# A change to a kernel

A Trainium2 kernel in Tile. Each change is traced through the code before it is run; then its result is given, and at the end why.

## The inputs

From the reference program:

~~~python
D_MODEL = 1024
BATCH = 1
SEQ = 1024
DEPTH = 1
HEAD_DIM = 64
FOX_HEADS = 8
FOX_WIDTH = FOX_HEADS * HEAD_DIM
DIFF_HEADS = 4
DIFF_QK_DIM = 64
DIFF_V_DIM = 2 * DIFF_QK_DIM
DIFF_WIDTH = DIFF_HEADS * DIFF_V_DIM
MIX_WIDTH = FOX_WIDTH + DIFF_WIDTH
D_FF = ((8 * D_MODEL + 767) // 768) * 256
BLOCK_Q = 128
EPS = 1e-6
NEG_INF = -1e30
SPLIT_SIZES = (
    FOX_WIDTH,
    FOX_WIDTH,
    FOX_WIDTH,
    FOX_HEADS,
    2 * DIFF_HEADS * DIFF_QK_DIM,
    2 * DIFF_HEADS * DIFF_QK_DIM,
    DIFF_WIDTH,
)
IN_WIDTH = sum(SPLIT_SIZES)
MIX_WIDTH_2 = D_MODEL
POOL_WIDTH = MIX_WIDTH_2 // 2
POOL_WINDOWS = (2, 4, 8, 16)
N_POOL_GROUPS = len(POOL_WINDOWS)
POOL_GROUP = POOL_WIDTH // N_POOL_GROUPS
NA_WIDTH = MIX_WIDTH_2 - POOL_WIDTH
NA_HEAD_DIM = 64
NA_HEADS = NA_WIDTH // NA_HEAD_DIM
GRID_W = 64
WIN_ROWS = 8
WIN_COLS = 16
COL_BLOCK = 16
COL_BAND = 2 * WIN_COLS
N_COL_BLOCKS = GRID_W // COL_BLOCK
D_FF_2 = 4 * D_MODEL
IN_WIDTH_2 = POOL_WIDTH + 3 * NA_WIDTH
def setup_inputs(seed=0):
    out = dict(first_inputs(seed))
    for name, value in second_inputs(seed + 1).items():
        if name != "x":
            out[name + "_2"] = value
    return out
def setup_inputs(seed=0):
    import zlib
    import numpy as np
    out = dict(_drawn_inputs(seed))
    spreads = {}
    factors = {'lambda_k1': 3.017,
     'lambda_q2': 3.182,
     'diff_norm_g': 4.685,
     'ffn_norm_g': 4.048,
     'norm_mix_g_2': 4.786,
     'norm_mlp_g_2': 3.349,
     'final_g_2': 2.875}
    for name, (base, spread) in spreads.items():
        noise = np.random.default_rng([zlib.crc32(name.encode()), seed]).standard_normal(out[name].shape)
        drawn = base * np.exp(spread * noise) if base else spread * noise
        out[name] = __import__('jax').numpy.asarray(drawn.astype(out[name].dtype))
    for name, factor in factors.items():
        out[name] = (out[name] * factor).astype(out[name].dtype)
    return out
~~~

## The kernel

This version passes the check below. Parts that the changes do not touch are left out, as marked.

~~~python
from contextlib import ExitStack
import numpy as np
import concourse.bass as bass
import concourse.tile as tile
from concourse import mybir
from concourse.masks import make_identity
from concourse._compat import with_exitstack
F32 = mybir.dt.float32
F32R = mybir.dt.float32r
AF = mybir.ActivationFunctionType
ALU = mybir.AluOpType
PSUM = bass.MemoryType.PSUM
DRAM = bass.MemoryType.DRAM
P = 128
NT = 8
NK = 8
S = 1024
EPS = 1e-6
NEG = -1e30
LAM_INIT = 0.2
BIG = 3.0e38
LAG = 2
# ... lines 23 to 27 left out
def f32(ap):
    return ap.bitcast(F32)
class Weights:
    def __init__(self, k, raw_pool, depth):
        self.k, self.raw_pool, self.depth = k, raw_pool, depth
        self.todo, self.loaded = [], []
        self.pool_low = False
    def add(self, aps):
        self.todo += aps
    def prefetch(self, depth=None):
        while self.todo and len(self.loaded) < (depth or self.depth):
            ap = self.todo.pop(0)
            n = ap.shape[-1]
            raw = self.raw_pool.tile([P, 2112], F32, tag="raw", name="raw")
            self.k.nc.sync.dma_start(raw[:, :n], ap)
            self.loaded.append((raw, n))
    def raw_piece(self):
        self.prefetch(1)
        raw, n = self.loaded.pop(0)
        self.prefetch()
        return raw[:, :n]
    def ring(self, *pools):
        self.slots = [p for p, n in pools for _ in range(n)]
    def get(self):
        self.prefetch(1)
        raw, n = self.loaded.pop(0)
        out, m = [], n // 2
        for k in range(2):
            pool = self.slots.pop(0)
            self.slots.append(pool)
            h = pool.tile([P, max(m, 1024)], F32R, tag="wh", name="wh")
            l = pool.tile([P, max(m, 1024)], F32R, tag="wl", name="wl")
            self.k.split(h[:, :m], l[:, :m], raw[:, k * m:(k + 1) * m], self.pool_low)
            out.append((h[:, :m], l[:, :m]))
        self.prefetch()
        return out
class Kern:
    def __init__(self, tc, ctx, a):
        self.tc, self.nc, self.a = tc, tc.nc, a
        nc = self.nc
        self.const = ctx.enter_context(tc.tile_pool(name="const", bufs=1))
        self.raw = ctx.enter_context(tc.tile_pool(name="rawp", bufs=2))
        self.sm = ctx.enter_context(tc.tile_pool(name="small", bufs=8))
        self.ps = ctx.enter_context(tc.tile_pool(name="ps", bufs=4, space=PSUM))
        self.dram = ctx.enter_context(tc.tile_pool(name="scr", bufs=1, space=DRAM))
        self.ident = self.const.tile([P, P], F32, name="ident")
        make_identity(nc, self.ident)
        self.mhalf = self.const.tile([P, 1], F32, name="mhalf")
        nc.vector.memset(self.mhalf, -0.5)
        self.w = Weights(self, self.raw, 2)
    def one(self):
        return self.ps.tile([P, 512], F32, tag="one", name="one", bufs=8)
    def stat(self, n=1):
        return self.sm.tile([P, n], F32, tag=f"st{n}", name="st")
    def split(self, h, l, src, pool=False):
        self.nc.scalar.activation(h, src, AF.Copy)
        (self.nc.gpsimd if pool else self.nc.vector).tensor_tensor(l, src, f32(h), ALU.subtract)
    def rstd(self, ss, width, pool=False):
        v = self.stat()
        (self.nc.gpsimd if pool else self.nc.vector).tensor_scalar(v, ss, 1.0 / width, EPS, ALU.mult, ALU.add)
        r = self.stat()
        self.nc.gpsimd.tensor_tensor(r, v, self.mhalf, ALU.pow)
        return r
    def rms(self, y, x, g, out=None, width=1024):
        ss = self.stat()
        self.nc.scalar.activation(y, x, AF.Square, accum_out=ss)
        r = self.rstd(ss, width)
        self.nc.vector.scalar_tensor_tensor(y if out is None else out, x, r, g, ALU.mult, ALU.mult)
    def gain(self, pool, i, name):
        g = pool.tile([P, 1024], F32, tag=name, name=name, bufs=1)
        self.nc.sync.dma_start(g, self.a["gains"][i:i + 1, :].partition_broadcast(P))
        return g
    def to_act(self, y, t):
        nc = self.nc
        actH, actL = self.act
        for b in range(2):
            ps = self.one()
            for j in range(4):
                k = 4 * b + j
                nc.tensor.transpose(ps[:, j * P:(j + 1) * P], y[:, k * P:(k + 1) * P], self.ident)
            v = ps.rearrange("p (k t) -> p k t", t=P)
            self.split(actH[:, 4 * b:4 * b + 4, t * P:(t + 1) * P],
                       actL[:, 4 * b:4 * b + 4, t * P:(t + 1) * P], v)
    def act_tiles(self, pool):
        aH = pool.tile([P, NK, S], F32R, name="actH")
        aL = pool.tile([P, NK, S], F32R, name="actL")
        self.act = (aH, aL)
        return aH, aL
    def proj_T(self, ps, w, cols, half, part=None):
        aH, aL = self.act
        n = 0
        for j in range(2):
            wH, wL = (y.rearrange("p (k c) -> p k c", k=4) for y in w[j])
            for w_, ac in ((wH, aH), (wH, aL), (wL, aH)):
                for k in range(4):
                    if part is None or n // 8 == part:
                        self.nc.tensor.matmul(ps, lhsT=w_[:, k, cols:cols + P],
                                              rhs=ac[:, 4 * j + k, half * 512:half * 512 + 512],
                                              start=(n == 0), stop=(n == 23))
                    n += 1
    def proj_tok(self, ps, w, t):
        aH, aL = self.act
        n = 0
        for j in range(2):
            wH, wL = (y.rearrange("p (k c) -> p k c", k=4) for y in w[j])
            for w_, ac in ((wH, aH), (wL, aH), (wH, aL)):
                for k in range(4):
                    self.nc.tensor.matmul(ps, lhsT=ac[:, 4 * j + k, t * P:(t + 1) * P], rhs=w_[:, k, :],
                                          start=(n == 0), stop=(n == 23))
                    n += 1
# ... lines 138 to 157 left out
        def one():
            nonlocal fd, nf
            g, c = fill.pop(0)
            g()
            fd += c
            nf += 1
# ... lines 164 to 199 left out
    def load_qk(self, pool, qd, kd, hd, bufs):
        nc = self.nc
        qh = pool.tile([P, S], F32R, tag="qh", name="qh", bufs=bufs)
        ql = pool.tile([P, S], F32R, tag="ql", name="ql", bufs=bufs)
        khl = pool.tile([P, S], F32R, tag="khl", name="khl", bufs=bufs)
        e = slice(hd * 64, (hd + 1) * 64)
        for j in range(2):
            h = slice(j * 64, (j + 1) * 64)
            nc.sync.dma_start(f32(khl)[h], kd[j, e])
            nc.sync.dma_start(f32(qh)[h], qd[0, e])
            nc.sync.dma_start(f32(ql)[h], qd[1, e])
        return qh, ql, khl
    def load_v(self, pool, vd, c0, n):
        nc = self.nc
        out = []
        kts = 1024 // n
        for j in range(NT // kts):
            v = pool.tile([P, 1024], F32R, tag="v", name="v", bufs=4)
            v = v.rearrange("p (t c) -> p t c", c=n)
            nc.sync.dma_start(f32(v), vd[:, j * kts:(j + 1) * kts, c0:c0 + n])
            out += [v[:, k, :] for k in range(kts)]
        return out
    def transposes(self, pool, pair, g):
        nc = self.nc
        out = []
        for m in range(g + 1):
# ... lines 226 to 233 left out
            ph = pool.tile([P, 512], F32R, tag="pth", name="pth", bufs=4)
            pl = pool.tile([P, 512], F32R, tag="ptl", name="ptl", bufs=4)
# ... lines 236 to 238 left out
    def head_out(self, pool, dst, ps, odd, n, view=None):
        nc = self.nc
        lo, hi = (64, 0) if odd else (0, 64)
        tmp = pool.tile([P, n], F32, tag="htmp", name="htmp", bufs=1)
        nc.scalar.activation(tmp[lo:lo + 64, :], ps[hi:hi + 64, :n], AF.Copy)
        a, b = ps[lo:lo + 64, :n], tmp[lo:lo + 64, :]
        if view:
            a, b = view(a), view(b)
        nc.vector.tensor_tensor(dst, a, b, ALU.add)
    def evac_qk(self, pool, ps, scale):
        nc = self.nc
        h = pool.tile([P, 512], F32R, tag="sh", name="sh")
        l = pool.tile([P, 512], F32R, tag="sl", name="sl")
        nc.scalar.activation(h, ps, AF.Copy, scale=scale)
        nc.vector.scalar_tensor_tensor(l, ps, scale, f32(h), ALU.mult, ALU.subtract)
        return h, l
    def norm_load(self, pool, gi):
        nc = self.nc
        xt, ys = [None] * NT, [None] * NT
        def load(t):
            xt[t] = pool.tile([P, S], F32, tag="e", name="xt", bufs=6)
            nc.sync.dma_start(xt[t], self.a["x"][t * P:(t + 1) * P, :])
        load(0)
        g = pool.tile([P, S], F32, tag="bias", name="gmix")
        nc.sync.dma_start(g, self.a["gains"][gi:gi + 1, :].partition_broadcast(P))
        load(1)
        load(2)
        self.w.prefetch(1)
        def norm(t):
            if t + 3 < NT:
                load(t + 3)
            ys[t] = pool.tile([P, S], F32, tag="b", name="y")
            self.rms(ys[t], xt[t], g)
        return norm, lambda t: self.to_act(ys[t], t)
    def block1_mix(self, enter_x):
        nc, tc, a = self.nc, self.tc, self.a
        mxd = [self.dram.tile([P, S], F32, name=f"mx{i}") for i in range(8)]
        vd = [self.dram.tile([P, NT, 512], F32, name=f"vd{i}") for i in range(4)]
        qd = [self.dram.tile([2, P, S], F32, name=f"q{i}") for i in range(8)]
        kd = [self.dram.tile([2, P, S], F32, name=f"k{i}") for i in range(8)]
        cd = self.dram.tile([8, S], F32, name="cd")
# ... lines 280 to 283 left out
        at_ctx = tc.tile_pool(name="att", bufs=2)
        at = at_ctx.__enter__()
        cT = at.tile([P, NT, 8], F32, name="cT", bufs=1)
        lam = at.tile([P, 1], F32, name="lam", bufs=1)
        tri = at.tile([P, P], F32, name="tri", bufs=1)
        gd = at.tile([P, P], F32, name="gd", bufs=1)
        at2_ctx = tc.tile_pool(name="att2", bufs=2)
        with tc.tile_pool(name="act", bufs=1, side="right") as apool, \
                tc.tile_pool(name="w1", bufs=2, side="right") as wp, \
                tc.tile_pool(name="stage", bufs=2, side="right") as st:
            self.act_tiles(apool)
            with tc.tile_pool(name="w1b", bufs=2, side="right") as wpb:
                self.w.ring((wp, 2), (wpb, 2))
                self.w.depth, self.w.pool_low = 1, True
                norm, trans = self.norm_load(at, 0)
                self.w.pool_low = False
                for t in range(NT):
                    norm(t)
                    if t == 1:
                        w = self.w.get()
                self.w.depth, self.w.pool_low = 2, True
                lf = at.tile([P, NT, 8], F32, name="lf", bufs=1)
                for t in range(NT + LAG):
                    if t < NT:
                        trans(t)
                    if t == 5:
                        w1 = self.w.get()
                        self.w.pool_low = False
                    if t >= LAG:
                        self.proj_v(st, w, vd, 0, t - LAG, lf)
                nc.sync.dma_start(tri, a["tri"])
                nc.sync.dma_start(gd, a["gd"][0:1, :].partition_broadcast(P))
                nc.vector.tensor_scalar(gd, gd, 1.0 - LAM_INIT, None, ALU.mult)
                self.lambda_(at, lam)
                for t in range(NT):
                    self.proj_v(st, w1, vd, 1, t, lf)
                    if t == 1:
                        finish = self.forget(at, lf, cT, cd)
                    if t == 3:
                        w = self.w.get()
# ... lines 324 to 330 left out
            at2 = at2_ctx.__enter__()
            self.w.ring((wp, 2))
            fill, done = [], {("f", 0): 0, ("f", 1): 0}
            for kind, i in self.FILL:
# ... lines 335 to 341 left out
            fox = lambda i: self.fox_pair(at, at2, i, qd[i], kd[i], vd, cd, cT, tri, mxd[i], done["f", i])
            diff = lambda h: self.diff_head(at, at2, h, qd[4 + h], kd[4 + h], vd, gd, lam, mxd[4 + h], done["d", h])
            units = fox(0) + fox(1) + diff(0) + fox(2) + diff(1) + fox(3) + diff(2) + diff(3)
            steps = self.pipeline(units)
# ... lines 346 to 354 left out
    FILL = (("v", 2), ("d", 0), ("f", 2), ("d", 1), ("f", 3), ("v", 3), ("d", 2), ("d", 3))
    def proj_v(self, st, w, vd, pc, t, lf=None):
# ... lines 357 to 360 left out
        vt = st.tile([P, 512], F32R, tag="sh", name="vt")
# ... lines 362 to 370 left out
        if pc == 0:
            nc.vector.tensor_copy(lf[:, t, :], ps[:, 256:264])
    def proj_v_all(self, st, vd, pc):
        w = []
        def f(t):
            if t == 0:
                w.append(self.w.get())
            self.proj_v(st, w[0], vd, pc, t)
        return [(lambda t=t: f(t), 2.6) for t in range(NT)]
    def proj_qk(self, st, qd, kd, i, w=None):
        nc = self.nc
        state = {"w": w}
        def f(qi, half, part):
            if state["w"] is None:
                state["w"] = self.w.get()
            if part == 0:
                state["ps"] = self.one()
            ps = state["ps"]
            self.proj_T(ps, state["w"], qi * P, half, part)
            if part == 2:
                hl = self.evac_qk(st, ps, 0.125 if qi == 0 else 1.0)
                for x in range(2):
                    nc.sync.dma_start((qd, kd)[qi][i][x, :, half * 512:(half + 1) * 512], f32(hl[x]))
        return [(lambda q=q, h=h, p=p: f(q, h, p), 1.73) for q in range(2) for h in range(2) for p in range(3)]
    def lambda_(self, vp, lam):
        nc, a = self.nc, self.a
        lv_ = vp.tile([P, 256], F32, tag="htmp", name="lv", bufs=1)
        lv = lv_.rearrange("p (a b) -> p a b", a=4)
        nc.sync.dma_start(lv_, a["lams"][0:1, :].partition_broadcast(P))
        prod = vp.tile([P, 64], F32, tag="dt1", name="lprod", bufs=1)
# ... lines 401 to 410 left out
    def forget(self, at, lfT, cT, cd):
        nc, a = self.nc, self.a
        mk = lambda nm: at.tile([8, S], F32, tag="e", name=nm, bufs=6)
        lf = mk("lf")
# ... lines 415 to 419 left out
        b = at.tile([8, 1], F32, tag="bf", name="bf", bufs=1)
# ... lines 421 to 438 left out
        def finish():
            ps = self.one()
            for t in range(NT):
                nc.tensor.transpose(ps[:, t * 8:t * 8 + 8], u[:, t * P:(t + 1) * P], self.ident[:8, :8])
            nc.vector.tensor_copy(cT.rearrange("p t h -> p (t h)"), ps[:, :64])
        return finish
    GROUPS = (2, 0, 3, 1)
    @staticmethod
    def pipeline(units, lags=(2, 3, 4)):
        out = []
        n = len(units)
        get = lambda k, j: units[k][j] if 0 <= k < n and len(units[k]) > j else []
        for k in range(-2, n + 5):
            out += get(k + 2, 4)
            s1, s2, s3, s4 = get(k, 0), *(get(k - d, j + 1) for j, d in enumerate(lags))
            h = (len(s1) + 1) // 2
            out += s1[:h] + s2 + s3[:1] + s1[h:] + s4 + s3[1:]
        return out
    def fox_pair(self, at, at2, i, qd, kd, vd, cd, cT, tri, mxd, need):
# ... lines 458 to 460 left out
        def load(hd):
            h = 2 * i + hd
            nc_row = at.tile([P, S], F32, tag="bias", name="negc")
            nc.sync.dma_start(nc_row, cd[h:h + 1, :].partition_broadcast(P))
            st[hd] = self.load_qk(at2, qd, kd, hd, 3) + (self.load_v(at2, vd[i // 2], (h % 4) * P, P), nc_row)
        def scores(u, hd, g, q):
            if u["first"] and hd == 0 and q == 0:
                st["mix"] = at2.tile([P, S], F32, tag="mix", name="mix", bufs=1)
# ... lines 469 to 473 left out
            b = at.tile([P, S], F32, tag="b", name="b")
# ... lines 475 to 477 left out
            e = at.tile([P, S], F32, tag="e", name="e", bufs=6)
# ... lines 479 to 499 left out
                def trans(u=u, g=g):
                    u["pts"] = self.transposes(at2, u["e"], g)
# ... lines 502 to 507 left out
    def diff_head(self, at, at2, h, qd, kd, vd, gd, lam, mxd, need):
# ... lines 509 to 511 left out
        def load():
            st["al"] = at.tile([P, S], F32, tag="bias", name="alibi")
            nc.sync.dma_start(st["al"], self.a["alibi"][:, h, :])
            st["qk"] = [self.load_qk(at2, qd, kd, c, 3) for c in range(2)]
            st["v"] = self.load_v(at2, vd[2 + h // 2], (h % 2) * 256, 256)
        def scores(u, g, q, c):
            if u["first"] and q == 0 and c == 0:
                st["mix"] = at2.tile([P, S], F32, tag="mix", name="mix", bufs=1)
# ... lines 520 to 524 left out
            if c == 0:
                e = at.tile([P, S], F32, tag="e", name="e", bufs=6)
            else:
                e = at.tile([P, S], F32, tag="b", name="e1")
# ... lines 529 to 532 left out
            else:
                e0 = u["e"][q][:, :nk]
                nc.gpsimd.tensor_scalar(e[:, :nk], e[:, :nk], r, lam, ALU.mult, ALU.mult)
                nc.gpsimd.tensor_scalar(e0, e0, u["r"], 1.0, ALU.mult, ALU.mult)
                nc.gpsimd.tensor_tensor(e0, e0, e[:, :nk], ALU.subtract)
        def values(u, g, q):
# ... lines 539 to 547 left out
            t1 = at.tile([P, P], F32, tag="dt1", name="dt1", bufs=1)
            t2 = at.tile([P, P], F32, tag="dt2", name="dt2", bufs=4)
# ... lines 550 to 556 left out
        def turn(u, g):
            tp = self.one()
            for q in range(2):
                nc.tensor.transpose(tp[:, q * P:(q + 1) * P], u["o"][q], self.ident)
            nc.scalar.activation(st["mix"][:, 2 * g * P:(2 * g + 2) * P], tp[:, :256], AF.Copy)
            if g == self.GROUPS[-1]:
                nc.sync.dma_start(mxd, st["mix"])
        for g in self.GROUPS:
            u = {"e": [], "o": [], "first": g == self.GROUPS[0]}
            def trans(u=u, g=g):
                u["pts"] = self.transposes(at2, u["e"], g)
# ... lines 568 to 572 left out
                          [(load, 0.0, need)] if u["first"] else []))
        return units
    def mix_raw(self, mxd, c):
        m = self.raw.tile([P, 2112], F32, tag="raw", name="mixin")
        m = m[:, :2048].rearrange("p (k t) -> p k t", k=2)
        for kk in range(2):
            self.nc.sync.dma_start(m[:, kk, :], mxd[2 * c + kk])
        return m
    def mix_load(self, mxd, c, m=None):
        if m is None:
            m = self.mix_raw(mxd, c)
        mh, ml = self.ahal()
        for kk in range(2):
            self.split(mh[:, kk, :], ml[:, kk, :], m[:, kk, :])
        return mh, ml
    def mix_ops(self, mxd, c):
        return self.mix_load(mxd, c) + (self.w.get(),)
    def w_out(self, x, mxd, cs):
        ops = {}
        def f(c, t):
            if t == 0:
                ops[c] = self.mix_ops(mxd, c)
            self.down(x, [ops[c]], t)
        return [(lambda c=c, t=t: f(c, t), 2.6) for c in cs for t in range(NT)]
    def w_out_early(self, x, mxd, cs, ops, mix0):
        def f(c, t):
            if c == cs[0] and t == 0:
                ops[c] = self.mix_load(mxd, c, m=mix0) + (self.w.get(),)
            elif t == 0:
                ops[c] += (self.w.get(),)
            if c == cs[0]:
                self.nc.sync.dma_start(x[t], self.a["x"][t * P:(t + 1) * P, :])
            if t == 4 and c + 1 not in ops and c != cs[-1]:
                ops[c + 1] = self.mix_load(mxd, c + 1)
            self.down(x, [ops[c]], t)
        return [(lambda c=c, t=t: f(c, t), 2.6) for c in cs for t in range(NT)]
    def ahal(self):
        return (self.ap.tile([P, 2, S], F32R, tag="ah", name="ah"),
                self.ap.tile([P, 2, S], F32R, tag="al", name="al"))
    AHEAD = 4
    def opened(self, es, name, bufs, side="left"):
        return es.enter_context(self.tc.tile_pool(name=name, bufs=bufs, side=side, reuse_waits="tile"))
    def sub(self, out, a, b, pool=True):
        (self.nc.gpsimd if pool else self.nc.vector).tensor_tensor(out, a, b, ALU.subtract)
    def add(self, out, a, b, pool=True):
        (self.nc.gpsimd if pool else self.nc.vector).tensor_tensor(out, a, b, ALU.add)
    def prod(self, ps, pairs, first, last=True):
        n, total = 0, 3 * len(pairs)
        for which in range(3):
            for ah, al, bh, bl in pairs:
                l, r = ((ah, bh), (ah, bl), (al, bh))[which]
                self.nc.tensor.matmul(ps, lhsT=l, rhs=r, start=(first and n == 0), stop=(n == total - 1),
                                      skip_group_check=True)
                n += 1
    def norm_tile(self, pool, x, t, gs, bufs):
        y = pool.tile([P, S], F32, tag="y", name="y", bufs=bufs)
        for g in gs[:-1]:
            self.rms(y, x[t], g, out=x[t])
        self.rms(y, x[t], gs[-1])
        return y
    def last_tile(self, pool, x, right, left, g, final):
        nc = self.nc
        y = pool.tile([P, S], F32, tag="y", name="y", bufs=4)
        v = None
        for c, f in ((512, right), (0, left)):
            f()
            xs = x[:, c:c + 512]
# ... lines 640 to 647 left out
        r = self.stat()
        nc.gpsimd.tensor_tensor(r, v, self.mhalf, ALU.pow)
        nc.scalar.activation(y[:, 512:], x[:, 512:], AF.Copy, scale=r)
        nc.vector.scalar_tensor_tensor(y[:, :512], x[:, :512], r, g[:, :512], ALU.mult, ALU.mult)
        for c, eng in ((0, nc.sync), (512, nc.scalar)):
            eng.dma_start(final[:, c:c + 512], y[:, c:c + 512])
    def turn_split(self, src, name, j):
        ps = self.one()
        for k in range(4):
            self.nc.tensor.transpose(ps[:, k * P:(k + 1) * P], src[:, k * P:(k + 1) * P], self.ident)
        h, l = self.acts[name]
        self.split(h[:, :, j * P:(j + 1) * P], l[:, :, j * P:(j + 1) * P], ps.rearrange("p (k t) -> p k t", t=P))
    def load_raw(self, src):
        t = self.raw.tile([P, 2112], F32, tag="raw", name="raw")[:, :src.shape[-1]]
        self.nc.sync.dma_start(t, src)
        return t
    def w_split(self, u, name, src, pool=False):
        h = self.wr.tile([P, 512], F32R, tag="wh", name="wh", bufs=8)
        l = self.wr.tile([P, 512], F32R, tag="wl", name="wl", bufs=8)
        self.split(h, l, src, pool)
        u[name] = (h, l)
    def w_sums(self, u, raw, pool):
        q = [raw[:, k * 512:(k + 1) * 512] for k in range(4)]
        s3 = pool.tile([P, 512], F32, tag="tq", name="s3", bufs=2)
        self.sub(s3, q[0], q[2])
        self.add(q[2], q[2], q[3])
        self.sub(q[0], q[2], q[0])
        self.sub(q[1], q[1], q[0])
        u["src"] = {"s2": q[0], "s1": q[2], "s3": s3, "a22": q[3], "s4": q[1]}
    def w_rest(self, u, *names):
        for n in names:
            self.w_split(u, n, u["src"][n])
    def wide(self, ps, u, w, act, first):
        (wh, wl), (bh, bl) = u[w], self.acts[act]
        self.prod(ps, [(wh[:, k * P:(k + 1) * P], wl[:, k * P:(k + 1) * P], bh[:, k, :], bl[:, k, :])
                       for k in range(4)], first)
    def wide_users(self, misc, md, n, gated, late):
        nc = self.nc
        where = [(c, p) for c, np_ in enumerate(self.chunks(n)) for p in range(np_)]
        def users(k):
            f = {}
            c, p = where[k]
            def new(q):
                f[q] = misc.tile([P, 512], F32, tag="y", name="f", bufs=6)
                return f[q]
            def store(q):
                late.append(lambda t=f[q]: nc.sync.dma_start(md[c][:, (0, 2, 1, 3)[q], p, :], t))
            def combine(dst, ps, other, neg):
                if neg:
                    nc.vector.tensor_tensor(dst, other, ps, ALU.subtract)
                else:
                    nc.vector.tensor_tensor(dst, ps, other, ALU.add)
            def gate(q, ps, other, neg=False):
                d = new(q)
                if other is not None:
                    combine(d, ps, other, neg)
                    ps = d
                nc.scalar.activation(d, ps, AF.Silu)
            def up(q, ps, other, neg=False):
                if other is None:
                    nc.vector.tensor_tensor(f[q], ps, f[q], ALU.mult)
                else:
                    t = misc.tile([P, 512], F32, tag="tq", name="cu", bufs=2)
                    combine(t, ps, other, neg)
                    nc.vector.tensor_tensor(f[q], t, f[q], ALU.mult)
                store(q)
            def relu(q, ps, other, neg=False):
                d = new(q)
                if other is not None:
                    combine(d, ps, other, neg)
                    ps = d
                nc.scalar.activation(d, ps, AF.Relu)
                nc.scalar.activation(d, d, AF.Square)
                store(q)
# ... lines 722 to 724 left out
    def chunks(n):
        return [min(4, n - k) for k in range(0, n, 4)]
    def ffn(self, x, xd, mxd, wo, close_w, gi, n, gated, wts, wd, md, finish):
        nc, tc = self.nc, self.tc
        E = mybir.EngineType
        L = self.AHEAD
        mixin = self.mix_raw(mxd, 3)
        wraw = self.load_raw(wo)
        close_w()
# ... lines 734 to 736 left out
        slot = lambda: op.tile([P, 4, 512], F32R, tag="o", name="o")
        two = lambda tag: (aB.tile([P, 4, 512], F32R, tag=tag + "h", name=tag + "h"),
                           aB.tile([P, 4, 512], F32R, tag=tag + "l", name=tag + "l"))
# ... lines 740 to 753 left out
        def stores(keep):
            while len(late) > keep:
                late.pop(0)()
        users = self.wide_users(misc, md, n, gated, late)
        G = len(users)
# ... lines 759 to 761 left out
        man.enter_context(tc.manual_schedule(engines={E.Activation, E.DVE, E.Pool, E.SP}))
        def p1(i):
            u = us[i]
            b = u["b"] = self.one()
            self.wide(b, u, "a11", "b11", True)
            u["p1"] = p1p.tile([P, 512], F32, tag="p1", name="p1")
            nc.scalar.activation(u["p1"], b, AF.Copy)
        def p2(i):
            u = us[i]
            self.wide(u["b"], u, "a12", "b21", False)
            u["use"](0, u["b"], None)
        raws = [first(0), first(1)]
        r = [None] * NT
        def scaled(t):
            nc.vector.scalar_tensor_tensor(x[t], x[t], r[t], g, ALU.mult, ALU.mult)
# ... lines 777 to 801 left out
        def sums(j):
            lo, hi = x[j], x[j + 4]
            t2 = misc.tile([P, 512], F32, tag="y", name="t2s", bufs=6)
            self.sub(lo[:, :512], hi[:, :512], lo[:, :512], False)
            self.sub(t2, hi[:, 512:], lo[:, :512], False)
            self.sub(hi[:, :512], hi[:, 512:], hi[:, :512])
            self.sub(lo[:, 512:], t2, lo[:, 512:])
            ts[j] = (("b22", hi[:, 512:]), ("t1", lo[:, :512]), ("t2", t2), ("t3", hi[:, :512]), ("t4", lo[:, 512:]))
        def turn(j):
            for nm, src in ts[j]:
                self.turn_split(src, nm, j)
# ... lines 813 to 832 left out
        raws.append(self.load_raw(wts[1]))
        wc = 4 * 512
        hid = lambda c, q: md[c][:, q].rearrange("p a b -> p (a b)")
        wsrc = lambda c, q, w: wd[c][:, q * w:(q + 1) * w]
        o2, o1, B = [], [], [None] * 4
        def operand(o, raw, part):
            if part == 0:
                o += [flat(slot()), flat(slot())]
            sl = slice(part * 1024, part * 1024 + 1024)
            self.split(o[-2][:, sl], o[-1][:, sl], raw[:, sl])
        for i in range(G):
            u = us[i]
# ... lines 845 to 850 left out
            mk = lambda nm: misc.tile([P, 512], F32, tag=nm, name=nm)
# ... lines 852 to 865 left out
            if not nxt:
                operand(o1, raws.pop(0), 1)
                B[0], B[1] = raws.pop(0), self.load_raw(wsrc(0, 1, wc))
            if nxt:
                stores(0)
# ... lines 871 to 893 left out
            if ahead:
                p2(i + L)
            if i == G - 4:
                t = self.raw.tile([P, 2112], F32, tag="raw", name="raw")[:, :wc]
                raws += [t, self.load_raw(wts[i + 2])]
                nc.sync.dma_start(t, wsrc(0, 2, wc))
            elif i + 2 < G:
                raws.append(self.load_raw(wts[i + 2]))
            if i == G - 3:
                raws.append(self.load_raw(hid(0, 0)))
            elif i == G - 2:
                raws.append(self.load_raw(wsrc(0, 0, wc)))
            if nxt:
                stores(1 if ahead else 0)
# ... lines 908 to 915 left out
        mt = lambda: mq.tile([P, 2048], F32, tag="mq", name="mq")
        A = [None] * 4
# ... lines 918 to 929 left out
        r_u = ExitStack()
        u23 = self.opened(r_u, "u23", 1, "right")
        U = u23.tile([P, 4, 512], F32, tag="u3", name="u3")
        for what, q in ((B, 3), (A, 1), (B, 2)):
            what[q] = self.load_to(wq, "wq", wsrc(0, q, wc) if what is B else hid(0, q))
        r2 = ExitStack()
        r2.callback(r_op.close)
# ... lines 937 to 940 left out
    def load_to(self, pool, tag, src):
        t = pool.tile([P, 2048], F32, tag=tag, name=tag)[:, :src.shape[-1]]
        self.nc.sync.dma_start(t, src)
        return t
    def ffn_deep(self, x, U, hid, wsrc, n, slot, mq, wq, ready, finish):
# ... lines 946 to 948 left out
        X = lambda q, j: x[(q // 2) * 4 + j][:, (q % 2) * 512:(q % 2) * 512 + 512]
# ... lines 950 to 956 left out
        def load(c, what, q):
            if c > end:
                return
            ch = chunks[c]
            w = ch["w"]
            if what == "A":
                ch["A"][q] = self.load_to(*((wq, "wq") if q == 1 else (mq, "mq")), hid(c, q))
            elif q < 2:
                ch["B"][q] = self.load_raw(wsrc(c, q, w))
            else:
                ch["B"][q] = self.load_to(wq, "wq", wsrc(c, q, w))
        def temps(c):
            ch = chunks[c]
            ch["sa"] = mq.tile([P, 2048], F32, tag="mq", name="sa")[:, :ch["w"]]
            ch["tb"] = wq.tile([P, 2048], F32, tag="wq", name="tb")[:, :ch["w"]]
        def halves(w):
            h = (w // 512 + 1) // 2 * 512
            return ((0, h), (h, w))
        def sums(c, k):
            ch = chunks[c]
            if k in ch["o"]:
                return
            A, B, w = ch["A"], ch["B"], ch["w"]
            if k == 5:
                temps(c)
            sa, tb = ch.get("sa"), ch.get("tb")
            fa, fb = {5: ((self.add, sa, A[2], A[3]), (self.sub, tb, B[1], B[0])),
                      6: ((self.sub, sa, sa, A[0]), (self.sub, tb, B[3], tb)),
                      3: ((self.sub, sa, A[1], sa), None),
                      7: ((self.sub, A[2], A[0], A[2]), (self.sub, B[1], B[3], B[1])),
                      4: (None, (self.sub, tb, tb, B[2]))}.get(k, (None, None))
            for f, pool in ((fa, True), (fb, False)):
                if f:
                    for lo, hi in halves(w):
                        f[0](f[1][:, lo:hi], f[2][:, lo:hi], f[3][:, lo:hi], pool)
            if k == 5:
                load(c + 1, "B", 0)
        def splits(c, k):
# ... lines 995 to 1001 left out
            o = {}
            def half(nm, src):
                h, l = o[nm] = [slot().rearrange("p a b -> p (a b)") for _ in range(2)]
                for lo, hi in halves(w):
                    self.split(h[:, lo:hi], l[:, lo:hi], src[:, lo:hi])
# ... lines 1007 to 1020 left out
        def mm(ps, o, j, start, np_):
            ah, al, bh, bl = o
            n, total = 0, 3 * np_
            for p in range(np_):
                sl, sb = slice(p * 512 + j * P, p * 512 + (j + 1) * P), slice(p * 512, p * 512 + 512)
                for l, r in ((ah, bh), (ah, bl), (al, bh)):
                    nc.tensor.matmul(ps, lhsT=l[:, sl], rhs=r[:, sb], start=(start and n == 0), stop=(n == total - 1),
                                     skip_group_check=True)
                    n += 1
        def acc(dst, ps, op=ALU.add):
            nc.vector.tensor_tensor(dst, dst, ps, op)
# ... lines 1032 to 1075 left out
    def na_v(self, pool, w, pc, t):
        nc = self.nc
        ps = self.one()
        self.proj_tok(ps[:, :256], w, t)
        vt = pool.tile([P, 512], F32R, tag="sh", name="vt", bufs=2)
        v4 = vt.rearrange("p (u s e) -> p u s e", u=2, s=4)
        s4 = ps[:, :256].rearrange("p (u s e) -> p u s e", u=2, s=2)
        self.split(v4[:, :, 0:4:3, :], v4[:, :, 1:3, :], s4)
        for r in range(2):
            nc.sync.dma_start(self.vnd[t // 2, :, (t % 2) * 2 + r, pc * 512:(pc + 1) * 512],
                              f32(vt)[r * 64:(r + 1) * 64])
    def block2_mix(self, x, mxd, w_out_start):
        nc, tc, a = self.nc, self.tc, self.a
        vnd = self.vnd
        qd = [self.dram.tile([2, P, S], F32, name=f"nq{i}") for i in range(4)]
        kd = [self.dram.tile([2, P, S], F32, name=f"nk{i}") for i in range(4)]
        with tc.tile_pool(name="na", bufs=2, side="right", reuse_waits="tile") as at, \
                tc.tile_pool(name="st2", bufs=2, side="right", reuse_waits="tile") as st:
# ... lines 1094 to 1112 left out
    def na_proj(self, at, st, qd, kd, i):
        nc = self.nc
        state = {"w": None}
        def f(qi, half, part):
# ... lines 1117 to 1124 left out
            h = st.tile([P, 512], F32R, tag="sh", name="sh")
            l = st.tile([P, 512], F32R, tag="sl", name="sl")
            f = at.tile([P, 512], F32, tag="ws", name="sf", bufs=1)
# ... lines 1128 to 1136 left out
            for x, sx in ((0, h), (1, l)):
                d, src = (qd, kd)[qi][i][x], f32(sx)
                if qi == 0:
                    d = d.rearrange("e (j f c) -> e j f c", j=4, f=2)[:, :, half, :]
                    src = src.rearrange("e (j c) -> e j c", j=4)
                else:
                    d = d[:, half * 512:(half + 1) * 512]
                nc.sync.dma_start(d, src)
        return [(lambda q=q, h=h, p=p: f(q, h, p), 1.73) for q in range(2) for h in range(2) for p in range(3)]
    def na_pair(self, at, i, qd, kd, vnd, mxd):
# ... lines 1147 to 1149 left out
        def load(hd):
            if hd == 0:
                st["mix"] = at.tile([P, S], F32, tag="mix", name="mix", bufs=2)
            st[hd] = self.load_qk(at, qd, kd, hd, 2)
        def scores(u, hd, j):
# ... lines 1155 to 1160 left out
            bias = at.tile([P, 2, 384], F32, tag="nbias", name="nbias")
            nc.sync.dma_start(bias.rearrange("p a b -> p (a b)"), self.a["nab"][h, j])
            u["v"] = at.tile([P, 4, P], F32R, tag="nv", name="nv", bufs=3)
            nc.sync.dma_start(f32(u["v"]), vnd[:, b0:b0 + 32, :, h * P:(h + 1) * P].rearrange("g c r e -> (c r) g e"))
            e = u["e"] = at.tile([P, 2, 384], F32, tag="ne", name="ne", bufs=3)
# ... lines 1166 to 1173 left out
        def trans(u):
            u["pts"] = []
            for blocks in (((0, 1), (1, 0), (0, 2), (1, 1)), ((0, 0), (1, 2))):
                tp = self.one()
                n = len(blocks) * P
                for m, (hf, kb) in enumerate(blocks):
                    nc.tensor.transpose(tp[:, m * P:(m + 1) * P], u["e"][:, hf, kb * P:(kb + 1) * P], self.ident)
                ph = at.tile([P, n], F32R, tag=f"nph{n}", name="nph", bufs=n // 256)
                pl = at.tile([P, n], F32R, tag=f"npl{n}", name="npl", bufs=n // 256)
                self.split(ph, pl, tp[:, :n])
                u["pts"].append((ph, pl))
        def values(u, hd, j):
            o = self.one()
            plan = [(1, 0, 0, 256, 0), (2, 0, 256, 256, 0), (0, 1, 0, 128, 0), (3, 1, 128, 128, 128)]
            for m, (g, s, off, n, col) in enumerate(plan):
                for x in range(2):
                    nc.tensor.matmul(o[:, col:col + n], lhsT=u["v"][:, g, :], rhs=u["pts"][s][x][:, off:off + n],
                                     start=(m == 0 and x == 0), stop=(m == 3 and x == 1))
            mix = st["mix"]
            dst = mix[hd * 64:(hd + 1) * 64].rearrange("p (r jj c) -> p r jj c", jj=4, c=16)[:, :, j, :]
            self.head_out(at, dst, o, hd == 1, 256, view=lambda t: t.rearrange("p (r c) -> p r c", c=16))
            if hd == 1 and j == 3:
                nc.sync.dma_start(mxd, mix)
# ... lines 1197 to 1203 left out
    def pool_mix(self, at, st, mxd):
        nc, a = self.nc, self.a
        wf = at.tile([P, 512], F32, tag="ws", name="wpf", bufs=1)
        nc.sync.dma_start(wf, a["wpool"])
        wh = at.tile([P, 512], F32R, name="wph", bufs=1)
        wl = at.tile([P, 512], F32R, name="wpl", bufs=1)
        self.split(wh, wl, wf)
        psc = at.tile([P, 4], F32, name="psc", bufs=1)
        nc.sync.dma_start(psc, a["pscale"])
        rc = at.tile([P, 64], F32, name="rc", bufs=1)
        nc.sync.dma_start(rc, a["rcount"].partition_broadcast(P))
        state = {}
        def proj(g, half, part):
            if g % 2 == 0 and half == 0 and part == 0:
                state["w"] = self.w.get()
            if half == 0 and part == 2:
                u = state["u"] = at.tile([P, 1040], F32, tag="u", name="u", bufs=1)
# ... lines 1221 to 1230 left out
        def sums(g, n):
            u, gs, size = state[g]["u"], state[g], 2 << g
            if n == 0:
                gs["s"], gs["m"] = at.tile([P, 1040], F32, tag="ws", name="ws", bufs=1), 1039
                nc.vector.tensor_tensor(gs["s"][:, :1039], u[:, 0:1039], u[:, 1:1040], ALU.add)
                return
            s = gs["s"]
            if n <= g:
                step = 1 << n
                m = gs["m"] = gs["m"] - step
                nc.vector.tensor_tensor(s[:, :m], s[:, 0:m], s[:, step:m + step], ALU.add)
                return
            off = 8 - size // 2
            edge = at.tile([P, 16], F32, tag="edge", name="edge")
            for k, t0 in ((0, 0), (1, S - 8)):
                ek, r_ = edge[:, k * 8:k * 8 + 8], rc[:, g * 16 + k * 8:g * 16 + k * 8 + 8]
                nc.vector.tensor_tensor(ek, s[:, off + t0:off + t0 + 8], r_, ALU.mult)
                nc.vector.tensor_tensor(ek, ek, u[:, 8 + t0:16 + t0], ALU.subtract)
            um = u[:, 8:8 + S]
            nc.vector.scalar_tensor_tensor(um, s[:, off:off + S], 1.0 / size, um, ALU.mult, ALU.subtract)
            nc.vector.tensor_copy(um[:, :8], edge[:, :8])
            nc.vector.tensor_copy(um[:, S - 8:], edge[:, 8:])
            gs["hl"] = []
            for half in range(2):
                mh = st.tile([P, 512], F32R, tag="sh", name="pmh")
                ml = st.tile([P, 512], F32R, tag="sl", name="pml")
                self.split(mh, ml, um[:, half * 512:half * 512 + 512])
                gs["hl"].append((mh, ml))
        def mixg(g):
            mix = at.tile([P, S], F32, tag="mix", name="mix", bufs=2)
            for half in range(2):
                sl = slice(half * 512, half * 512 + 512)
                mh, ml = state[g]["hl"][half]
                ps = self.one()
                for n, (w_, m2) in enumerate(((wh, mh), (wh, ml), (wl, mh))):
                    nc.tensor.matmul(ps, lhsT=w_[:, g * P:(g + 1) * P], rhs=m2, start=(n == 0), stop=(n == 2))
                nc.scalar.activation(mix[:, sl], ps, AF.Copy, scale=psc[:, g:g + 1])
            nc.sync.dma_start(mxd[g], mix)
        out = []
# ... lines 1270 to 1277 left out
    def run(self, out):
        nc, tc, a = self.nc, self.tc, self.a
        ex = ExitStack()
        ex.enter_context(tc.manual_schedule(engines={mybir.EngineType.PE}))
        opened = self.opened
        rx, rw = ExitStack(), ExitStack()
        def enter_x():
            xp = opened(rx, "xres", 1, "right")
            wH = opened(rw, "wH", 3, "right")
            self.ap = opened(rw, "ahal", 2, "right")
            self.w.ring((wH, 3))
            self.w.pool_low = True
            self.ops = {}
            return [xp.tile([P, S], F32, name=f"x{t}") for t in range(NT)]
        x, mxd = self.block1_mix(enter_x)
        xd = [self.dram.tile([P, S], F32, name=f"xd{t}") for t in range(NT)]
        hidden = lambda nm, n: [self.dram.tile([P, 4, np_, 512], F32, name=f"{nm}{c}")
                                for c, np_ in enumerate(self.chunks(n))]
        self.vnd = self.dram.tile([4, 64, 4, 1024], F32, name="vn")
# ... lines 1297 to 1299 left out
        def finish1(stage, x, steps, l2, r2, u23):
# ... lines 1301 to 1308 left out
            npool = opened(nf, "nf", 1)
            gs = [self.gain(npool, i, n) for i, n in ((2, "gfin"), (3, "gmix2"))]
            ys, rs = [None] * NT, [None] * NT
            wh, wl = (u23.tile([P, 4, 512], F32R, tag=nm, name="w" + nm).rearrange("p a b -> p (a b)")
                      for nm in ("u2", "u3"))
            w0 = [(wh[:, k * 1024:(k + 1) * 1024], wl[:, k * 1024:(k + 1) * 1024]) for k in range(2)]
            def square(t):
                ss = self.stat()
                nc.scalar.activation(ys[t], x[t], AF.Square, accum_out=ss)
                rs[t] = self.rstd(ss, S, True)
            def norms(n):
                if n < NT:
                    ys[n] = npool.tile([P, S], F32, tag="y", name="y", bufs=4)
                    square(n)
                if 0 <= n - 1 < NT:
                    t = n - 1
                    nc.vector.scalar_tensor_tensor(x[t], x[t], rs[t], gs[0], ALU.mult, ALU.mult)
                    square(t)
                if 0 <= n - 2 < NT:
                    t = n - 2
                    nc.vector.scalar_tensor_tensor(ys[t], x[t], rs[t], gs[1], ALU.mult, ALU.mult)
# ... lines 1330 to 1375 left out
        mxd2 = [self.dram.tile([P, S], F32, name=f"my{i}") for i in range(8)]
        left = ExitStack()
        def w_out_start():
            st["actp"].close()
            self.ap = opened(left, "ahal2", 2)
            wX2 = opened(left, "wX2", 1)
            self.w.slots.append(wX2)
            self.w.add([a["wo2"][i] for i in range(3)])
            return self.mix_load(mxd2, 0) + (self.w.get(),)
# ... lines 1385 to 1387 left out
        def close_w():
            left.close()
            r3.close()
        def finish2(stage, x, steps, l2, r2, u23):
# ... lines 1392 to 1395 left out
            with tc.tile_pool(name="nf2", bufs=1, reuse_waits="tile") as npool:
                g = self.gain(npool, 5, "gfinal")
                ys, rs = [None] * NT, [None] * NT
                def norms(n):
                    if n < NT - 1:
                        ys[n] = npool.tile([P, S], F32, tag="y", name="y", bufs=4)
                        ss = self.stat()
                        nc.scalar.activation(ys[n], x[n], AF.Square, accum_out=ss)
                        rs[n] = self.rstd(ss, S, True)
                    if n:
                        t = n - 1
                        nc.vector.scalar_tensor_tensor(ys[t], x[t], rs[t], g, ALU.mult, ALU.mult)
                        nc.sync.dma_start(out[t * P:(t + 1) * P, :], ys[t])
# ... lines 1409 to 1429 left out
@with_exitstack
def body(ctx: ExitStack, tc: tile.TileContext, out, a):
    Kern(tc, ctx, a).run(out)
def _pieces(w, cols):
    w = w[:, cols]
    return w.reshape(8, P, w.shape[1]).transpose(1, 0, 2).reshape(P, -1)
def _down(w):
    n = w.shape[0] // 256
    return w.reshape(n, 2, P, w.shape[1]).transpose(0, 2, 1, 3).reshape(n, P, -1)
def _quads(w):
    return w.reshape(2, 4, P, 2, P).transpose(2, 3, 0, 1, 4).reshape(P, -1)
def _deep(w):
    w = w.reshape(-1, 2, P, 2, 512)
    return [w[c:c + 4].transpose(2, 1, 3, 0, 4).reshape(P, -1) for c in range(0, w.shape[0], 4)]
def _nab(rpb):
    rows, cols = np.arange(16), np.arange(64)
# ... lines 1446 to 1462 left out
def _layouts(i):
    A = {k: np.asarray(v) for k, v in i.items()}
# ... lines 1465 to 1504 left out
def kernel(**inputs):
# ... lines 1506 to 1510 left out
    for name, a in _layouts(inputs).items():
        arrays[f"in_{name}_dram"] = a
        args[name] = nc.dram_tensor(f"in_{name}_dram", a.shape, mybir.dt.from_np(a.dtype), kind="ExternalInput").ap()
    out = nc.dram_tensor("out_0_dram", (S, 1024), F32, kind="ExternalOutput").ap()
# ... lines 1515 to 1519 left out
~~~

## The check

Each version is built for the chip and then run in the instruction-level simulator with its race detector on. The run must end, and the outputs must be finite and agree with the reference within bounds. A version can fail by a data race, a semaphore race, a deadlock, NaN or inf, wrong values, a read of memory that it has not written, or a refusal by the build. The simulator fills memory that was never written with NaN and refuses most reads of bytes that still belong to an earlier tile. Tile gives a tile its slot at its first write; tiles of one tag take their slots in the order in which the code first writes them, while other ready work may be reordered; a deadlock over slots is found when the kernel is built.

## Change 1, to the kernel above

~~~diff
--- before.py
+++ after.py
@@ -38,7 +38,7 @@
         while self.todo and len(self.loaded) < (depth or self.depth):
             ap = self.todo.pop(0)
             n = ap.shape[-1]
-            raw = self.raw_pool.tile([P, 2112], F32, tag="raw", name="raw")
+            raw = (self.wider if n > 2048 else self.raw_pool).tile([P, max(n, 2048)], F32, tag="raw", name="raw")
             self.k.nc.sync.dma_start(raw[:, :n], ap)
             self.loaded.append((raw, n))
     def raw_piece(self):
@@ -55,8 +55,8 @@
         for k in range(2):
             pool = self.slots.pop(0)
             self.slots.append(pool)
-            h = pool.tile([P, max(m, 1024)], F32R, tag="wh", name="wh")
-            l = pool.tile([P, max(m, 1024)], F32R, tag="wl", name="wl")
+            h = pool.tile([P, max(-(-m // 64) * 64, 1024)], F32R, tag="wh", name="wh")
+            l = pool.tile([P, max(-(-m // 64) * 64, 1024)], F32R, tag="wl", name="wl")
             self.k.split(h[:, :m], l[:, :m], raw[:, k * m:(k + 1) * m], self.pool_low)
             out.append((h[:, :m], l[:, :m]))
         self.prefetch()
@@ -66,13 +66,17 @@
         self.tc, self.nc, self.a = tc, tc.nc, a
         nc = self.nc
         self.const = ctx.enter_context(tc.tile_pool(name="const", bufs=1))
+        self.const.tile([P, 32], F32, name="padl")
+        padr = ctx.enter_context(tc.tile_pool(name="padr", bufs=1, side="right"))
+        padr.tile([P, 56], F32, name="padr")
         self.raw = ctx.enter_context(tc.tile_pool(name="rawp", bufs=2))
         self.sm = ctx.enter_context(tc.tile_pool(name="small", bufs=8))
         self.ps = ctx.enter_context(tc.tile_pool(name="ps", bufs=4, space=PSUM))
         self.dram = ctx.enter_context(tc.tile_pool(name="scr", bufs=1, space=DRAM))
         self.ident = self.const.tile([P, P], F32, name="ident")
         make_identity(nc, self.ident)
-        self.mhalf = self.const.tile([P, 1], F32, name="mhalf")
+        self.cols = self.const.tile([P, 64], F32, name="cols")
+        self.mhalf, self.lam = self.cols[:, 0:1], self.cols[:, 1:2]
         nc.vector.memset(self.mhalf, -0.5)
         self.w = Weights(self, self.raw, 2)
     def one(self):
@@ -284,7 +288,7 @@
         at_ctx = tc.tile_pool(name="att", bufs=2)
         at = at_ctx.__enter__()
         cT = at.tile([P, NT, 8], F32, name="cT", bufs=1)
-        lam = at.tile([P, 1], F32, name="lam", bufs=1)
+        lam = self.lam
         tri = at.tile([P, P], F32, name="tri", bufs=1)
         gd = at.tile([P, P], F32, name="gd", bufs=1)
         at2_ctx = tc.tile_pool(name="att2", bufs=2)
@@ -292,8 +296,10 @@
                 tc.tile_pool(name="w1", bufs=2, side="right") as wp, \
                 tc.tile_pool(name="stage", bufs=2, side="right") as st:
             self.act_tiles(apool)
-            with tc.tile_pool(name="w1b", bufs=2, side="right") as wpb:
-                self.w.ring((wp, 2), (wpb, 2))
+            with tc.tile_pool(name="w1b", bufs=2, side="right") as wpb, \
+                    tc.tile_pool(name="w1c", bufs=1, side="right") as wpc:
+                self.w.wider = wpc
+                self.w.slots = [wpc, wpc, wp, wp, wpc, wpc, wpb, wpb]
                 self.w.depth, self.w.pool_low = 1, True
                 norm, trans = self.norm_load(at, 0)
                 self.w.pool_low = False
@@ -302,7 +308,7 @@
                     if t == 1:
                         w = self.w.get()
                 self.w.depth, self.w.pool_low = 2, True
-                lf = at.tile([P, NT, 8], F32, name="lf", bufs=1)
+                lf = at.tile([P, P], F32, tag="dt2", name="lf", bufs=4)[:, :64].rearrange("p (t h) -> p t h", h=8)
                 for t in range(NT + LAG):
                     if t < NT:
                         trans(t)
@@ -573,8 +579,8 @@
                           [(load, 0.0, need)] if u["first"] else []))
         return units
     def mix_raw(self, mxd, c):
-        m = self.raw.tile([P, 2112], F32, tag="raw", name="mixin")
-        m = m[:, :2048].rearrange("p (k t) -> p k t", k=2)
+        m = self.raw.tile([P, 2048], F32, tag="raw", name="mixin")
+        m = m.rearrange("p (k t) -> p k t", k=2)
         for kk in range(2):
             self.nc.sync.dma_start(m[:, kk, :], mxd[2 * c + kk])
         return m
@@ -658,7 +664,7 @@
         h, l = self.acts[name]
         self.split(h[:, :, j * P:(j + 1) * P], l[:, :, j * P:(j + 1) * P], ps.rearrange("p (k t) -> p k t", t=P))
     def load_raw(self, src):
-        t = self.raw.tile([P, 2112], F32, tag="raw", name="raw")[:, :src.shape[-1]]
+        t = self.raw.tile([P, 2048], F32, tag="raw", name="raw")[:, :src.shape[-1]]
         self.nc.sync.dma_start(t, src)
         return t
     def w_split(self, u, name, src, pool=False):
@@ -894,7 +900,7 @@
             if ahead:
                 p2(i + L)
             if i == G - 4:
-                t = self.raw.tile([P, 2112], F32, tag="raw", name="raw")[:, :wc]
+                t = self.raw.tile([P, 2048], F32, tag="raw", name="raw")[:, :wc]
                 raws += [t, self.load_raw(wts[i + 2])]
                 nc.sync.dma_start(t, wsrc(0, 2, wc))
             elif i + 2 < G:
@@ -1208,7 +1214,7 @@
         wh = at.tile([P, 512], F32R, name="wph", bufs=1)
         wl = at.tile([P, 512], F32R, name="wpl", bufs=1)
         self.split(wh, wl, wf)
-        psc = at.tile([P, 4], F32, name="psc", bufs=1)
+        psc = at.tile([P, 64], F32, name="psc", bufs=1)[:, :4]
         nc.sync.dma_start(psc, a["pscale"])
         rc = at.tile([P, 64], F32, name="rc", bufs=1)
         nc.sync.dma_start(rc, a["rcount"].partition_broadcast(P))
@@ -1231,7 +1237,7 @@
         def sums(g, n):
             u, gs, size = state[g]["u"], state[g], 2 << g
             if n == 0:
-                gs["s"], gs["m"] = at.tile([P, 1040], F32, tag="ws", name="ws", bufs=1), 1039
+                gs["s"], gs["m"] = at.tile([P, 1088], F32, tag="ws", name="ws", bufs=1), 1039
                 nc.vector.tensor_tensor(gs["s"][:, :1039], u[:, 0:1039], u[:, 1:1040], ALU.add)
                 return
             s = gs["s"]
@@ -1241,7 +1247,7 @@
                 nc.vector.tensor_tensor(s[:, :m], s[:, 0:m], s[:, step:m + step], ALU.add)
                 return
             off = 8 - size // 2
-            edge = at.tile([P, 16], F32, tag="edge", name="edge")
+            edge = at.tile([P, 24], F32, tag="edge", name="edge")[:, :16]
             for k, t0 in ((0, 0), (1, S - 8)):
                 ek, r_ = edge[:, k * 8:k * 8 + 8], rc[:, g * 16 + k * 8:g * 16 + k * 8 + 8]
                 nc.vector.tensor_tensor(ek, s[:, off + t0:off + t0 + 8], r_, ALU.mult)
~~~

### Trace

1. Hunks in order.
 - `prefetch`: raw tile comes from `self.wider` when n > 2048, else `raw_pool`; its width becomes `max(n, 2048)`.
 - `get`: wh/wl widths are rounded up to a multiple of 64.
 - `__init__`: adds `padl` [P,32], a right-side pool `padr` [P,56], and `cols` [P,64] whose columns 0 and 1 are `mhalf` and `lam`.
 - `block1_mix`: `lam = self.lam`; new pool `w1c` (bufs=1, right side); `self.w.wider = wpc`; an eight-entry `self.w.slots` replaces `ring`.
 - `lf` becomes a 64-column view of a "dt2" tile.
 - `mix_raw`, `load_raw`, the `i == G - 4` tile: width 2112 becomes 2048.
 - `psc`, `ws`, `edge`: wider tiles, `psc` and `edge` sliced back.

2. `prefetch`. Is `wider` set before a piece above 2048 is taken? `Weights.__init__` does not set it. The `block1_mix` assignment stands before `self.norm_load(at, 0)`, whose `self.w.prefetch(1)` is the first printed prefetch. The first `proj_v` piece carries 264 columns (`ps[:, 256:264]` is copied when `pc == 0`), so n = 8 x 264 = 2112 and its raw tile is [P,2112] in `wpc`. The 256-column pieces give n = 2048 and a [P,2048] tile in `rawp`. Lines 280 to 283, which may fill `todo`, are left out. The printed order sets the name first.

3. `get` widths. For n = 2112, m = 1056, and -(-1056 // 64) * 64 = 1088, so h and l are [P,1088] and are used as `[:, :1056]`. For n = 2048, m = 1024 and the width stays 1024. `proj_tok` rearranges the 1056 columns with k=4 into 264 each. The shapes agree, and no operand reaches columns 1056 to 1087.

4. `cols`. Who writes each column before it is read? `nc.vector.memset(self.mhalf, -0.5)` writes column 0 in `__init__`, before any `rstd`. Column 1 is handed to `self.lambda_(at, lam)`, as the old tile was, before the attention units read it; its final write is in left-out lines. The columns are different bytes, so the later lam write does not alter `mhalf`. Both are [P,1] operands at 4-byte offsets, which the Trainium skill's SBUF page on operand start alignment permits for fp32.

5. `padl` and `padr` are never accessed, so no bytes of them are read. Their effect is on placement only.

6. The slot list, first trip. The list is `[wpc, wpc, wp, wp, wpc, wpc, wpb, wpb]`. The get at `t == 1` of the norm loop runs `for k in range(2)` with `pool = self.slots.pop(0)`. For k = 0 the pool is `wpc`: h0 has tag "wh", l0 has tag "wl". For k = 1 the pool is `wpc` again: h1 has tag "wh", l1 has tag "wl". `w1c` is opened with `bufs=1`, and `pool.tile(..., tag="wh", name="wh")` gives no bufs of its own. So "wh" has one slot and "wl" has one slot in that pool, while two tiles of each tag are requested by one call. The old list was `[wp, wp, wpb, wpb]` over pools of two buffers, so h0 and h1 had a slot each there.

7. Can h0 be released before h1 is written? `get` returns both pairs as `w`. They are read by `self.proj_v(st, w, vd, 0, t - LAG, lf)` for t - LAG = 0 to 7. The weights appear in `proj_tok` as `w[j]`, j = 0 then 1. Part of `proj_v` is left out, but `proj_tok` is the routine that fits its 264-column psum output, and all of `w` is handed over on each trip.
 - Token tile 0: 12 matmuls read h0/l0, then 12 read h1/l1, ending at n = 23.
 - Token tile 1: the first 12 read h0/l0 again.
 - Token tile 7: its first 12 are the last readers of h0/l0, and its final 12 the last of h1/l1.
 So h0's release follows the j = 0 matmuls of tile 7.

8. Might the PE do every j = 0 group first and so free h0? `run` enters `tc.manual_schedule(engines={mybir.EngineType.PE})`, which leaves PE instructions in written order. Tile 0's j = 1 matmuls precede tile 1's j = 0 matmuls. They read h1, whose first write is `nc.scalar.activation(h, src, AF.Copy)` in the second `split`. That write needs the only "wh" slot of `wpc`, still held by h0. The cycle is: h1 write waits for h0 release; h0 release waits for tile 7's matmuls; those wait behind tile 0's j = 1 matmuls; those wait for h1. The same holds for l0 and l1. Even with free ordering, tile 0's one psum accumulation needs both pieces, and eight psum banks for eight open groups would be required. Nothing printed breaks the cycle.

9. Does the raw tile in `wpc` matter? Tag "raw" is separate from "wh" and "wl", with one slot and one 2112-wide tile, so it adds no wait.

10. Later gets: the second takes `wp` twice (two buffers, fine), the third takes `wpc` twice again with one buffer, repeating the conflict, and a fourth would take `wpb`. The third is followed by left-out lines, so its lifetime after `w1c` closes is not settled here.

11. Space in this phase. `w1c` needs 8448 + 4352 + 4352 = 17152 bytes per partition. Beside it: `act` 65536, `w1` 16384, `w1b` 16384, `rawp` 16384, stage about 8192, and "e" 24576, "b" 8192, "bias" 8192 in `att`, plus a few KiB. That is about 170 KiB, well under the 208 KiB the Trainium skill's SBUF page calls usable. `w1b` and `w1c` close before `at2` opens, so the build should reach slot scheduling.

12. `lf`. The [P,128] "dt2" tile has four slots, and `[:, :64]` rearranged to (8, 8) matches `lf[:, t, :]`. `diff_head` uses the tag only later, and `forget` reads it before that. No conflict shows.

13. Remaining widths. `mix_raw` holds 2 x 1024 = 2048. `wc = 4 * 512` = 2048, and `w_sums` reads four 512 blocks, so 2048 fits. `ws` at 1088 covers index 1039. `edge[:, k * 8:k * 8 + 8]` stays inside 16, and `psc` keeps four columns. These close.

14. Weighing: the only fault is the one-buffer `w1c` asked for two live tiles per tag in a single `get`. It holds on every schedule and is met at the first weight load, when the build allots slots. The forecast is a deadlock over slots.

Verdict before the run: it deadlocks (chance of passing: 4 in 100).

### Result

The version deadlocked.

~~~text
DeadlockException: Deadlock detected!
Tile wh_169 (needed by I-171, InstActivation from kernel.py::87) is waiting for a slot of tag 'wh' (without tag= or offset=, a tile's tag is its name) of pool 'w1c' (bufs=1); all of that tag's slots are held by wh_165.
Tile y_205 (needed by I-207, InstActivation from kernel.py::97) is waiting for a slot of tag 'b' of pool 'att' (bufs=2); all of that tag's slots are held by y_187, y_197.
Tile raw_1020 (needed by I-1021, InstDMACopy from kernel.py::42) is waiting for a slot of tag 'raw' (without tag= or offset=, a tile's tag is its name) of pool 'rawp' (bufs=2); all of that tag's slots are held by raw_412, raw_770.
Tile wh_1174 (needed by I-1176, InstActivation from kernel.py::87) is waiting for a slot of tag 'wh' (without tag= or offset=, a tile's tag is its name) of pool 'w1' (bufs=2); all of that tag's slots are held by wh_404, wh_408.
If the tiles on a line above must be live at the same time, raise bufs= for their tag or give some of them another tag.
  line 1521, in kernel: with _tile.TileContext(nc) as tc:
~~~

## Trying a fix

Steps 6 to 8 already found this fault: within the first `get`, `wh_169` is the second weight half, held off by the first half `wh_165` in `w1c` (bufs=1). The `y_205`, `raw_1020` and `wh_1174` lines name other pools and stand behind that wait. Both halves need slots.

~~~diff
--- before.py
+++ after.py
@@ -39,5 +39,6 @@
             ap = self.todo.pop(0)
             n = ap.shape[-1]
-            raw = (self.wider if n > 2048 else self.raw_pool).tile([P, max(n, 2048)], F32, tag="raw", name="raw")
+            raw = (self.wider if n > 2048 else self.raw_pool).tile([P, max(n, 2048)], F32, tag="raw", name="raw",
+                                                                   bufs=1 if n > 2048 else 2)
             self.k.nc.sync.dma_start(raw[:, :n], ap)
             self.loaded.append((raw, n))
@@ -298,5 +299,5 @@
             self.act_tiles(apool)
             with tc.tile_pool(name="w1b", bufs=2, side="right") as wpb, \
-                    tc.tile_pool(name="w1c", bufs=1, side="right") as wpc:
+                    tc.tile_pool(name="w1c", bufs=2, side="right") as wpc:
                 self.w.wider = wpc
                 self.w.slots = [wpc, wpc, wp, wp, wpc, wpc, wpb, wpb]
~~~

Two slots for `wh` and two for `wl` hold both halves of the first `get`, and its third call reuses them after the first projection. Keeping one wide `raw` slot limits `w1c` to 8448 + 4 x 4352 = 25856 bytes, 8704 more than before; the traced total of about 170 KiB leaves room. Left-out tiles and the third piece's lifetime past the closing of `w1c` remain the risks, both probably harmless. Chance of passing: 86 in 100.

The patched version passed the check.

The build now orders and the check passes, so the patch cures the fault, at 8704 more bytes in `w1c`. The explicit `bufs=1 if n > 2048 else 2` only caps the wide raw tile; no run tested that hunk alone. The forecast's "about 170 KiB" is false: the listed items make 180992 bytes, near 177 KiB. Its calm about left-out tiles was a guess that held in the simulator; the patched version was not run on a chip.

## Why change 1 failed

The rule follows from the code: tiles of one tag that must be live together need as many slots in their pool. A tile made with no count of its own takes the pool's `bufs`, and one `get` makes two such tiles per tag.

Before the change, `ring((wp, 2), (wpb, 2))` drew each pair from `w1` or `w1b`, and both pools had `bufs=2`. That count protected these lines.

On a chip. The build stops while the instructions are being ordered, so no program exists and nothing reaches a chip.

The trace in hindsight. One figure proves false: step 11's "about 170 KiB". The items it lists add to 180992 bytes, about 177 KiB, before the few KiB more; that is still under 208 KiB, so its conclusion stands. Steps 6 to 8 decided the case and hold. The message shows only the "wh" half; the matching claim for "wl" in step 8 has no line of its own there.

The bytes of `w1c` in step 11 hold: 8448 + 4352 + 4352 = 17152. The build reached slot ordering as that step expected, and the patched version, which needs more room, fits as well.

Step 7 inferred `proj_v`'s use of `proj_tok` from its output width, as part of `proj_v` is left out. Steps 2, 4 and 10 also leaned on left-out lines. The patched version changes nothing but `bufs` counts, so its pass settles `lam`, `lf`, the widths and the later gets for the check.

To carry over. When a list of weight pools is rewritten, count how many tiles of one tag a single `get` draws from each pool and keeps live together, and compare that with the pool's `bufs`.
